# A change to a kernel

A Trainium2 kernel in raw Bass. Each change is traced through the code before it is run; then its result is given, and at the end why.

## The inputs

From the reference program:

~~~python
D_MODEL = 1024
BATCH = 1
SEQ = 512
DEPTH = 2
N_MIXERS = 2
D_FF = 4 * D_MODEL
RMS_EPS = 1e-6
NEG_INF = -1e30
GDN_HEADS = D_MODEL // 128
GDN_DK = 128
GDN_DV = 128
GDN_CONV = 5
GDN_CHUNK = 64
GDN_QKV = GDN_HEADS * (2 * GDN_DK + GDN_DV)
GDN_IN = GDN_QKV + GDN_HEADS * GDN_DV + 4 * GDN_HEADS
DSWA_CONFIGS = ((128, 1), (512, 4), (2048, 16))
DSWA_HEADS_PER_GROUP = 6
DSWA_HEAD_DIM = 64
DSWA_HEADS = len(DSWA_CONFIGS) * DSWA_HEADS_PER_GROUP
DSWA_WIDTH = DSWA_HEADS * DSWA_HEAD_DIM
REL_BUCKETS = 32
REL_MAX_DIST = 1024
N_LAYERS_A = (DEPTH + 1) // 2
N_LAYERS_B = DEPTH // 2
CTX_LEN = 256
GRID_W = 64
N_EVEN = (DEPTH + 1) // 2
N_ODD = DEPTH // 2
EPS = 1e-6
D_FOURIER = D_MODEL // 2
N_FOURIER_GROUPS = 4
FOURIER_GROUP_DIM = D_FOURIER // N_FOURIER_GROUPS
D_HYENA = D_MODEL // 2
HYENA_EMB_DIM = 33
HYENA_BANDS = (HYENA_EMB_DIM - 1) // 2
HYENA_FILTER_WIDTH = 64
HYENA_TARGET = 1e-2
HYENA_FAST_DECAY_PCT = 0.3
HYENA_SLOW_DECAY_PCT = 1.5
MLA_HEADS = 16
def setup_inputs(seed=0):
    out = dict(first_inputs(seed))
    for name, value in second_inputs(seed + 1).items():
        if name != "x":
            out[name + "_2"] = value
    return out
def setup_inputs(seed=0):
    import zlib
    import numpy as np
    out = dict(_drawn_inputs(seed))
    spreads = {}
    factors = {'norm_mix': 2.884,
     'norm_final': 2.813,
     'rel_bias': 7.22,
     'gdn_norm_w': 4.082,
     'ctx_2': 14.773,
     'norm1_2': 8.0,
     'norm2_2': 55.784,
     'b_mod_2': 3.84,
     'ffn_conv_b_2': 200.0,
     'hy_conv_b_2': 30.902,
     'hy_filt_b1_2': 8.0,
     'hy_filt_b2_2': 6.175,
     'hy_filt_b3_2': 5.754,
     'hy_freq_2': 8.0,
     'mla_q_a_norm_2': 200.0,
     'mla_kv_a_norm_2': 200.0,
     'mla_q_norm_2': 200.0,
     'mla_k_norm_2': 200.0,
     'norm_mlp': 5.451}
    for name, (base, spread) in spreads.items():
        noise = np.random.default_rng([zlib.crc32(name.encode()), seed]).standard_normal(out[name].shape)
        drawn = base * np.exp(spread * noise) if base else spread * noise
        out[name] = __import__('jax').numpy.asarray(drawn.astype(out[name].dtype))
    for name, factor in factors.items():
        out[name] = (out[name] * factor).astype(out[name].dtype)
    return out
~~~

## The kernel

This version passes the check below. Parts that the changes do not touch are left out, as marked.

~~~python
from contextlib import ExitStack, contextmanager
import math
import numpy as np
import concourse.bass as bass
from concourse import mybir
F32 = mybir.dt.float32
F32R = mybir.dt.float32r
ALU = mybir.AluOpType
ACT = mybir.ActivationFunctionType
AX = mybir.AxisListType.X
P = 128
T = 512
TC = 256
D = 1024
KD = D // P
# ... lines 16 to 20 left out
NCH = T // CH
# ... lines 22 to 25 left out
GT = HG * E2 // P
DW_TILES = 3 * GT
BUCKETS, MAX_DIST = 32, 1024
FT = 512
# ... lines 30 to 32 left out
QK = NOPE + ROPE
# ... lines 34 to 38 left out
class Order:
    def __init__(self, eng, sem, turn=None, per_turn=0):
        self.eng, self.sem, self.turn, self.per_turn, self.n = eng, sem, turn, per_turn, 0
    def add(self, ins):
        self.n += 1
        return ins.then_inc(self.sem, 1)
    def wait(self):
        self.eng.wait_ge(self.sem, self.n if self.turn is None else self.turn * self.per_turn + self.n)
    def __call__(self, ins):
        self.add(ins)
        self.wait()
# ... lines 50 to 74 left out
        self.next, self.ahead = None, 0
class Core:
# ... lines 77 to 85 left out
        for g, after in zip(gemms, gemms[1:]):
# ... lines 87 to 93 left out
        self.ps = [ctx.enter_context(nc.psum_tensor(f"bank{i}", [P, 512], F32)) for i in range(8)]
# ... lines 95 to 102 left out
    def stage(self, name, *signals):
        nc = self.nc
        with ExitStack() as ctx:
            sems = [ctx.enter_context(nc.semaphore(f"{name}_{s}", num=self.STAGE_SEMS + k))
                    for k, s in enumerate(signals)]
            with nc.Block(name) as block:
                yield (block, *sems)
            nc.all_engine_barrier(sems_to_clear=range(self.STAGE_SEMS, self.STAGE_SEMS + max(1, len(sems))))
# ... lines 111 to 126 left out
        return next(g for g in self.gemms if g.c0 <= c < g.c0 + g.count)
# ... lines 128 to 146 left out
    def split_low(self, pool, g):
        def chunk(n, at, turn):
            slot = (g.s0 + at) % SPLIT
            pool.wait_ge(self.high_ready, n + (g.s0 + 1))
            pool.tensor_tensor(self.low[:, slot, 0:g.floats], self.ring[:, (g.c0 + at) % RING, 0:g.floats],
                               self.high[:, slot, 0:g.floats], ALU.subtract).then_inc(self.low_ready, 1)
        rounds(pool, g.ahead, g.count, RING, chunk)
        if g.next:
# ... lines 155 to 157 left out
            pool.tensor_tensor(self.low[:, slot, 0:after.floats], self.ring[:, after.c0 % RING, 0:after.floats],
                               self.high[:, slot, 0:after.floats], ALU.subtract).then_inc(self.low_ready, 1)
# ... lines 160 to 222 left out
class Norm:
# ... lines 224 to 226 left out
    def __init__(self, core, streams, squares=None):
        self.core, self.streams, self.to = core, streams, squares
# ... lines 229 to 240 left out
    def add_partitions(self, pe, s, sq, n):
        pe.wait_ge(self.added, s + 1)
        pe.matmul(self.core.ps[6 + s][:, 0:n], self.core.ones[:, :], sq[:, 0, :], start=True, stop=True).then_inc(self.summed, 1)
# ... lines 244 to 268 left out
    def vector(self, dve):
        core, HALF = self.core, self.HALF
# ... lines 271 to 277 left out
        def low(out, parts, k):
            dve.wait_ge(self.rounded, done)
            dve.tensor_tensor(parts[1][:, k, :], out[:, k, :], parts[0][:, k, :], ALU.subtract).then_inc(self.parts_ready, 1)
        before = None
# ... lines 282 to 293 left out
class LateNorm(Norm):
    late = True
    def __init__(self, core, x, squares, gain, parts):
        self.core, self.x, self.sq, self.gain, self.parts = core, x, squares, gain, parts
    def high(self, act):
        for k in range(KD):
            act.activation(self.parts[0][:, k, :], self.x[:, k, :], ACT.Copy, scale=self.gain[:, k:k + 1]).then_inc(self.rounded, 1)
    def square(self, act):
        for lo in (0, self.HALF):
# ... lines 303 to 308 left out
    def vector(self, dve):
        order = Order(dve, self.order)
        high, low = self.parts
        for k in range(KD):
            dve.wait_ge(self.rounded, k + 1)
            dve.scalar_tensor_tensor(out=low[:, k, :], in0=self.x[:, k, :], scalar=self.gain[:, k:k + 1], in1=high[:, k, :],
                                     op0=ALU.mult, op1=ALU.subtract).then_inc(self.parts_ready, 1)
# ... lines 316 to 319 left out
    def normed(self, dve):
# ... lines 321 to 323 left out
def load_beside(sp, loads, loaded):
    for dst, src in loads:
        sp.dma_start(dst[:, :] if len(dst.shape) == 2 else dst[:, :, :], src).then_inc(loaded, 16)
def norm_stage(core, name, loads, norm):
    with core.stage(name, "loaded", *Norm.SIGNALS) as (block, loaded, *sems):
        norm.signals(sems)
        @block.sync
        def _(sp):
            load_beside(sp, loads, loaded)
            core.stream_weights(sp, core.sent - RING)
            sp.wait_ge(loaded, 16 * len(loads))
# ... lines 335 to 343 left out
def residual_gemm_stage(core, name, g, streams):
# ... lines 345 to 348 left out
    with ExitStack() as ctx:
        high, low = [core.sb(f"{name}_{part}", [P, 2, KC, WIDE], ctx, F32R) for part in ("high", "low")]
        with core.stage(name, "act_high", "act_low", "summed", "drained") as (block, act_high, act_low, summed, drained):
# ... lines 352 to 426 left out
def tiles_of(t, lo=0, n=T):
    return lambda k, tiles: t[:, bass.ds(k, tiles), lo:lo + n]
def mlp_stages(core, name, up, down, gain):
    with ExitStack() as ctx:
        hid = core.sb(name + "_hidden", [P, FF1 // P, T], ctx)
        with ExitStack() as inner:
# ... lines 433 to 435 left out
            with core.stage(name + "_up", "drained", "rectified", *Norm.SIGNALS) as (block, drained, rectified, *sems):
# ... lines 437 to 463 left out
def gdn_in_stage(core, g, norm, parts, conv, gate_z, loads):
    PAD = CONV // 2
    with ExitStack() as ctx:
# ... lines 467 to 470 left out
        with core.stage("gdn_in", "loaded", "drained", "convolved", "silued", "dve_order", *Norm.SIGNALS) as (
# ... lines 472 to 474 left out
            def _(sp):
                load_beside(sp, loads, loaded)
                core.stream_weights(sp, g.c0 + g.count)
                sp.wait_ge(loaded, 16 * len(loads))
# ... lines 479 to 536 left out
def gdn_gates_stage(core, wab, tri, table):
    with ExitStack() as ctx:
        NC = 2 * H1
        wide = lambda name: core.sb(name, [P, NCH, NC], ctx)
        ab = core.sb("ab", [P, NCH, 2 * NC], ctx)
        u, neg, e, w1, ln, beta, g, Gs, last, eG = [wide("gates_" + n) for n in
            ("u", "abs", "exp", "one_plus", "ln", "beta", "g", "G", "last", "eG")]
        ea = core.sb("exp_a_log", [P, NC], ctx)
        with core.stage("gdn_gates", "projected", "ready", "exped", "summed", "dve_order", "act_order") as (
# ... lines 546 to 550 left out
            def _(pe):
# ... lines 552 to 561 left out
                pe.matmul(ps_last, core.ones[:, :], g[:, :, :], start=True, stop=True).then_inc(summed, 1)
            @block.vector
            def _(dve):
# ... lines 565 to 590 left out
                o.wait()
# ... lines 592 to 602 left out
            def _(act):
# ... lines 604 to 607 left out
                act.activation(beta[:, :, :], ab[:, :, NC:2 * NC], ACT.Exp, scale=-1.0).then_inc(exped, 1)
                act.wait_ge(dve_order, 4)
                act.activation(ln[:, :, :], w1[:, :, :], ACT.Ln).then_inc(exped, 1)
# ... lines 611 to 613 left out
                act.activation(w1[:, :, :], ps_last, ACT.Exp).then_inc(exped, 1)
class ModulationRows:
# ... lines 616 to 620 left out
        self.core, self.g, self.silu, self.columns = core, g, silu, columns
        self.row = core.sb("mod_row", [2, 2, P], ctx)
        self.kept = core.sb("mod_turned", [P, 2 * self.PER_TURN], ctx)
# ... lines 624 to 628 left out
        return next(p for p in range(len(self.PHASES)) if x < sum(self.PHASES[:p + 1]))
# ... lines 630 to 657 left out
    def keep(self, act, i, p):
        lo, hi = sum(self.PHASES[:p]), sum(self.PHASES[:p + 1])
        act.wait_ge(self.mod_turned, i * self.PER_TURN + hi)
        act.activation(self.kept[:, 2 * lo:2 * hi], self.core.ps[self.COLUMN_BANKS[p]][:, 2 * lo:2 * hi], ACT.Copy).then_inc(self.mod_kept, 1)
# ... lines 662 to 664 left out
def gdn_chunks_stage(core, conv, table, tri, negm, level, g_mod, silu, mod_columns):
    G4 = 4
    h4 = lambda t: t.rearrange("p (c n) -> p c n", c=NCH)
    with ExitStack() as ctx:
# ... lines 669 to 682 left out
        ps = core.ps
# ... lines 684 to 694 left out
        with core.stage("gdn_chunks", *names) as (block, *sems):
# ... lines 696 to 704 left out
            def _(pe):
                with pe.Fori(0, PAIRS) as i:
                    for x in range(4):
                        pe.wait_ge(squares, i * 2 + (x // 2 + 1))
                        pe.matmul(ps[x][:, :], core.ones[:, :], sq[:, x, :], start=True, stop=True).then_inc(norm_sums, 1)
# ... lines 710 to 712 left out
                    for n in range(4):
                        pe.wait_ge(qk_ready, i * 2 + 2) if n < 2 else pe.wait_ge(v_staged, i + 1)
                        for c in range(NCH):
                            src = (k if n < 2 else v)[:, n % 2, at(c)]
                            last = pe.transpose(ps[4 + n][:, at(c)], src, core.ident[:, :])
                        last.then_inc(turned, 1)
                    for hh in range(2):
# ... lines 720 to 731 left out
                        for d in range(2):
                            pe.wait_ge(gU_ready, i * 4 + (2 * hh + d + 1))
                            pe.matmul(ps[2 + d][:, :], core.ones[:, :], gU[:, d, :], start=True, stop=True).then_inc(G_wide, 1)
# ... lines 735 to 798 left out
            def _(act):
                with act.Fori(0, PAIRS) as i:
# ... lines 801 to 813 left out
                    for hh in range(2):
                        for d in range(2):
# ... lines 816 to 819 left out
                            act.activation(dec[:, d, :], dec[:, d, :], ACT.Exp, scale=-1.0).then_inc(decays, 1)
# ... lines 821 to 865 left out
            def _(dve):
                dve.sem_inc(pair_done, 1)
                with dve.Fori(0, PAIRS) as i:
# ... lines 869 to 880 left out
                    for hh in range(2):
# ... lines 882 to 899 left out
                        for lv in range(LEVELS):
                            for d in range(2):
                                n = (hh * LEVELS + lv) * 2 + d
                                g = 2 * hh + d
                                if lv == 0:
                                    dve.wait_ge(masked, i * 4 * LEVELS + (n + 1))
                                    dve.tensor_tensor(h4(Tm[:, d, :]), eye, h4(Am[:, d, 0, :]), ALU.subtract).then_inc(tT_ready, 1)
                                    dve.wait_ge(p_sums, i * 4 * LEVELS + (n + 1))
                                    dve.tensor_tensor(h4(Tp[:, g, :]), eye, h4(ps[6 + d][:, :]), ALU.subtract).then_inc(t_ready, 1)
                                    continue
                                dve.wait_ge(p_sums, i * 4 * LEVELS + (n + 1))
                                dve.tensor_tensor(Tp[:, g, :], Tp[:, g, :], ps[6 + d][:, :], ALU.subtract).then_inc(t_ready, 1)
                                if lv < LEVELS - 1:
                                    dve.wait_ge(pT_sums, i * 4 * (LV - 1) + (hh * (LV - 1) + lv - 1) * 2 + d + 1)
                                    dve.tensor_tensor(Tm[:, d, :], Tm[:, d, :], ps[2 + d][:, :], ALU.subtract).then_inc(tT_ready, 1)
                    dve.wait_ge(tok_ready, i * 4 + 4)
                    for s in range(NCH):
                        if s:
# ... lines 918 to 923 left out
                            o.wait()
                        for g in range(G4):
                            c = chunk_of(g % 2, s)
                            src = R[:, at(g)] if s else vtok[:, g // 2, at(c)]
# ... lines 928 to 954 left out
                        if s == NCH // 2 - 1:
                            o.wait()
                    o.add(rows.store(dve, i))
                    o.wait()
                    dve.sem_inc(pair_done, 1)
                    o.end()
def gdn_norm_stage(core, conv, gate_z, pick):
    QUARTERS = 4
    GROUPS = H1 // QUARTERS
    with ExitStack() as ctx:
        inv = core.sb("gdn_norm_inverse", [P, GROUPS, T], ctx)
        with core.stage("gdn_norm", "squared", "summed", "rooted", "inverted", "spread", "scaled") as (
                block, squared, summed, rooted, inverted, spread, scaled):
            @block.scalar
            def _(act):
# ... lines 970 to 973 left out
                for gr in range(GROUPS):
                    act.wait_ge(summed, gr + 1)
                    act.activation(inv[:, gr, :], core.ps[gr][:, :], ACT.Sqrt, scale=1.0 / DK, bias=core.eps[:, 0:1]).then_inc(rooted, 1)
            @block.tensor
            def _(pe):
# ... lines 979 to 984 left out
                for h in range(H1):
# ... lines 986 to 988 left out
                    pe.matmul(core.ps[2 + h % 4][:, :], pick[:, h % QUARTERS, :], inv[:, h // QUARTERS, :], start=True, stop=True).then_inc(spread, 1)
            @block.vector
            def _(dve):
                for gr in range(GROUPS):
                    dve.wait_ge(rooted, gr + 1)
                    dve.reciprocal(inv[:, gr, :], inv[:, gr, :]).then_inc(inverted, 1)
# ... lines 995 to 1003 left out
def window_bias_stage(core, a, bias0, bias12):
    scratch = core.nc.dram_tensor("bias_by_distance", [HG, 8 * P], F32, kind="Internal").ap()
    WIDTHS = (4 * P, 2 * P, 2 * P)
    with ExitStack() as ctx:
# ... lines 1008 to 1016 left out
        with core.stage("window_bias", "loaded", "spread", "masked", "stored", "laid", "flipped", "kept") as (
                block, loaded, spread, masked, stored, laid, flipped, kept):
            @block.sync
            def _(sp):
                for dst, src in ((rel, "rel_table"), (hot, "rel_onehot"), (mask, "window_mask"), (flip, "flip")):
                    sp.dma_start(dst[:, :], a[src]).then_inc(loaded, 16)
# ... lines 1023 to 1030 left out
            def _(pe):
# ... lines 1032 to 1038 left out
                for n, (src, _dst, w) in enumerate(FLIPS):
                    if n >= 4:
                        pe.wait_ge(kept, n - 3)
                    pe.matmul(core.ps[n % 4][:, 0:w], flip[:, :], src, start=True, stop=True).then_inc(flipped, 1)
            @block.scalar
            def _(act):
                for n, (_src, dst, w) in enumerate(FLIPS):
                    act.wait_ge(flipped, n + 1)
                    act.activation(dst, core.ps[n % 4][:, 0:w], ACT.Copy).then_inc(kept, 1)
# ... lines 1048 to 1055 left out
def copy_gemm_stage(core, name, g, norm, parts, dst):
    with core.stage(name, "drained", "copied", *Norm.SIGNALS) as (block, drained, copied, *sems):
# ... lines 1058 to 1081 left out
def windows_stage(core, gi, qkv, bias, maxes, sums):
# ... lines 1083 to 1091 left out
    with ExitStack() as ctx:
# ... lines 1093 to 1096 left out
        ps = core.ps
        names = ("staged", "v_turned", "v_ready", "score_sums", "scored", "maxed", "exped", "p_turned", "pT_ready", "o_sums",
                 "o_ready", "turn_done", "dve_order")
        with core.stage(f"windows{gi}", *names) as (block, staged, v_turned, v_ready, score_sums, scored, maxed, exped,
# ... lines 1101 to 1105 left out
            def _(act):
                with act.Fori(0, GT) as i:
                    act.wait_ge(turn_done, i + 1)
                    for x, dst in enumerate((q2, k2, v2)):
                        src = qkv[:, bass.ds(i + (x * DW_TILES + gi * GT), 1), :].rearrange("p a t -> p (a t)")
                        act.activation(dst[:, :, :], order(src), ACT.Copy).then_inc(staged, 1)
# ... lines 1112 to 1176 left out
            def _(dve):
                dve.sem_inc(turn_done, 1)
                with dve.Fori(0, GT) as i:
# ... lines 1180 to 1211 left out
                    for dst, src in ((maxes, nmax), (sums, den)):
                        o.add(dve.tensor_scalar(dst[:, gi, bass.ds(i * 8, 8)], src[:, :], 1.0, None, ALU.mult))
                    o.wait()
                    dve.sem_inc(turn_done, 1)
                    o.end()
def blend_stage(core, a, qkv, maxes, sums):
    with ExitStack() as ctx:
# ... lines 1219 to 1222 left out
        with core.stage("blend", *names) as (block, loaded, turned, centred, exped, alpha_ready, spread, blended, dve_order):
# ... lines 1224 to 1231 left out
            def _(pe):
                for x, src in enumerate((maxes, sums)):
                    for g in range(3):
                        for b in range(4):
                            last = pe.transpose(core.ps[3 * x + g][0:HG, b * P:(b + 1) * P],
                                                src[:, g, :].rearrange("p (h b) -> p b h", b=4)[:, b, :], core.ident[:, :])
# ... lines 1238 to 1245 left out
            def _(dve):
                o = Order(dve, dve_order)
                for x, dst in enumerate((rows, den)):
                    for g in range(3):
                        dve.wait_ge(turned, 3 * x + g + 1)
                        out = dst[:, g, :]
                        out = out.rearrange("h (r m) -> h r m", r=4) if g == 0 else out.rearrange("h (m r) -> h r m", r=4)
                        o.add(dve.tensor_copy(out, core.ps[3 * x + g][0:HG, :].rearrange("h (r m) -> h r m", r=4)))
                o.wait()
                o(dve.tensor_tensor(top[:, :], rows[:, 0, :], rows[:, 1, :], ALU.min))
                o(dve.tensor_tensor(top[:, :], top[:, :], rows[:, 2, :], ALU.min))
                dve.tensor_tensor(rows[:, :, :], top[:, :].unsqueeze(1).broadcast_to([HG, 3, T]), rows[:, :, :], ALU.subtract) \
# ... lines 1258 to 1263 left out
                dve.tensor_tensor(rows[:, :, :], rows[:, :, :], tot[:, :].unsqueeze(1).broadcast_to([HG, 3, T]), ALU.mult) \
# ... lines 1265 to 1268 left out
def whole(t):
    return t[tuple(slice(None) for _ in t.shape)]
class Modulation:
    def __init__(self, core, layer):
        self.raw = core.sb(f"mod{layer}", [P, 2, 6 * KD])
        self.scale = core.sb(f"mod{layer}_gain", [P, 2, 2, KD])
    def shift(self, half, s):
        return self.raw[:, s, half * 3 * KD:half * 3 * KD + KD]
    def gain(self, half, s):
        return self.scale[:, half, s, :]
    def gate(self, half, s):
        return self.raw[:, s, (half * 3 + 2) * KD:(half * 3 + 3) * KD]
def modulation_stage(core, columns, mods):
    N = 6 * KD
    with core.stage("modulation", "dve_order") as (block, dve_order):
        @block.vector
        def _(dve):
            o = Order(dve, dve_order)
            for layer, mod in enumerate(mods):
                o(dve.tensor_tensor(mod.raw[:, :, :], columns[:, layer * 2 * N:(layer + 1) * 2 * N].rearrange("p (n s) -> p s n", s=2),
                                    core.params("b_mod", layer * N, N).unsqueeze(1).broadcast_to([P, 2, N]), ALU.add))
                for half, norm in enumerate(("norm1", "norm2")):
                    scale = mod.raw[:, :, (half * 3 + 1) * KD:(half * 3 + 2) * KD]
                    dve.scalar_tensor_tensor(out=mod.scale[:, half, :, :], in0=scale, scalar=1.0,
                                             in1=core.params(norm, layer * KD, KD).unsqueeze(1).broadcast_to([P, 2, KD]),
                                             op0=ALU.add, op1=ALU.mult)
BOTH = T + TC
BLOCKS = BOTH // P
JOINT = BOTH + 2
CTX0 = T + 2
STREAMS = ((0, T, 0, T // P), (T, TC, T // P, TC // P))
def zero_edges(dve, padded):
    dve.memset(padded[:, :, 0:1], 0.0)
    dve.memset(padded[:, :, T + 1:T + 3], 0.0)
    return dve.memset(padded[:, :, JOINT + 1:JOINT + 2], 0.0)
def hyena_filter_stage(core, a, Hr, Hi, cs):
    W = 64
    EMB = 33
    TWO_PI = 2.0 * math.pi
    C1 = 6.28125
    C2 = float(np.float32(np.floor((TWO_PI - C1) * 2.0 ** 21) / 2.0 ** 21))
    C3 = TWO_PI - C1 - C2
    MAGIC = 1.5 * 2.0 ** 23
    PI = float(np.nextafter(np.float32(math.pi), np.float32(0)))
    with ExitStack() as ctx:
        sb = lambda name, shape: core.sb("filt_" + name, shape, ctx)
        z, w1, w23, w4 = sb("z", [EMB, BOTH]), sb("w1", [EMB, W]), sb("w23", [W, 2, W]), sb("w4", [W, 2 * FT])
        decay = sb("decay", [P, 2, BLOCKS, FT])
        u, kk, sn = sb("u", [W, BOTH]), sb("turns", [W, BOTH]), sb("sin", [W, BOTH])
        f = sb("taps", [P, 2, BLOCKS, FT])
# ... lines 1319 to 1336 stand in the diff
                    lhs = w1[:, :] if layer == 0 else w23[:, layer - 1, :]
                    src = z if layer == 0 else sn
                    for b, (lo, hi) in enumerate(halves):
# ... lines 1340 to 1345 stand in the diff
                        if n >= 2:
                            pe.wait_ge(tapped, n - 1)
                        pe.matmul(ps[2 + d][:, :], sn[:, b * P:(b + 1) * P], w4[:, d * FT:(d + 1) * FT], start=True, stop=True) \
                          .then_inc(tap_sums, 1)
                n = 0
                for s, (lo, L, b0, nb) in enumerate(STREAMS):
                    for b in range(nb):
                        for d in range(2):
                            n += 1
                            pe.wait_ge(absed, n)
# ... lines 1356 to 1377 stand in the diff
                    if layer:
                        dve.wait_ge(sines, layer)
                    bias = core.params("filt", layer, 1)[0:W]
                    for b, (lo, hi) in enumerate(halves):
                        o.add(dve.tensor_scalar(u[:, lo:hi], ps[b][0:W, 0:hi - lo], bias, freq, ALU.add, ALU.mult))
                    o.wait()
                    o(dve.tensor_scalar(kk[:, :], u[:, :], 1.0 / TWO_PI, MAGIC, ALU.mult, ALU.add))
                    o(dve.tensor_scalar(kk[:, :], kk[:, :], -MAGIC, None, ALU.add))
# ... lines 1386 to 1413 stand in the diff
                    act.wait_ge(reduced, layer + 1)
                    act.activation(sn[:, :], u[:, :], ACT.Sin).then_inc(sines, 1)
                for b in range(BLOCKS):
                    for d in range(2):
                        n = 2 * b + d
                        act.wait_ge(tapped, n + 1)
                        if n >= 2:
                            act.wait_ge(normed, n - 1)
                        act.activation(ab[:, d, :], f[:, d, b, :], ACT.Abs).then_inc(absed, 1)
class Tables:
    loads = 2
    def __init__(self, core, ctx, name, a, key):
        self.long = core.sb(name + "_x", [P, 2, T // P, T], ctx)
        self.short = core.sb(name + "_ctx", [P, 2, TC // P, TC], ctx)
        self.src = a[key + "_x"], a[key + "_ctx"]
    def load(self, eng, sem):
        for dst, src in zip((self.long, self.short), self.src):
            eng.dma_start(dst[:, :, :, :], src).then_inc(sem, 16)
    def rows(self, part, s, b):
        return (self.long, self.short)[s][:, part, b, :]
    def forward(self, part, s, b, ft):
        return self.rows(part, s, b)[:, ft * P:(ft + 1) * P]
def mixer_in_stage(core, g, norm, parts, uh):
    FTILES = FT // P
# ... lines 1438 to 1440 left out
    with ExitStack() as ctx:
        padded = core.sb("hy_padded", [P, 2, JOINT + 2], ctx)
        with core.stage("mixer_in", "drained", "dve_order", "loop_order", *Norm.SIGNALS) as (block, drained, dve_order, loop_order, *sems):
# ... lines 1444 to 1482 left out
def fourier_stage(core, a, tables):
    G = FT // P
    tokens = lambda gr, b: core.h[:, G + gr, b * P:(b + 1) * P] if b < T // P else core.hc[:, G + gr, b * P - T:(b + 1) * P - T]
    with ExitStack() as ctx:
        chan = core.sb("fourier_channels", [P, 2 * P], ctx)
        af = core.sb("fourier_half", [P, 2, BLOCKS, 2 * P], ctx)
        ps = core.ps
        with core.stage("fourier", "loaded", "half_sums", "halved", "sums", "kept") as (block, loaded, half_sums, halved, sums, kept):
# ... lines 1491 to 1495 left out
            def _(pe):
                pe.wait_ge(loaded, 48)
                for gr in range(G + 1):
                    if gr < G:
                        for b in range(BLOCKS):
                            n = gr * BLOCKS + b
# ... lines 1502 to 1505 left out
                    if gr >= 1:
                        pe.wait_ge(halved, gr * BLOCKS)
                        for s, (lo, L, b0, nb) in enumerate(STREAMS):
                            bank = ps[4 + 2 * s + gr % 2][:, 0:L]
                            if gr >= 3:
                                pe.wait_ge(kept, 2 * (gr - 3) + s + 1)
                            for b in range(nb):
                                for part in range(2):
                                    last = pe.matmul(bank, af[:, (gr - 1) % 2, b0 + b, part * P:(part + 1) * P], tables.rows(part, s, b),
                                                     start=b == 0 and part == 0, stop=b == nb - 1 and part == 1)
                            last.then_inc(sums, 1)
            @block.vector
            def _(dve):
                for n in range(G * BLOCKS):
# ... lines 1520 to 1525 left out
            def _(act):
                for gr in range(1, G + 1):
                    for s, (lo, L, b0, nb) in enumerate(STREAMS):
                        act.wait_ge(sums, 2 * (gr - 1) + s + 1)
                        act.activation((core.h, core.hc)[s][:, gr - 1, :], ps[4 + 2 * s + gr % 2][:, 0:L], ACT.Copy).then_inc(kept, 1)
def hyena_stage(core, a, uh, Hr, Hi, cs, inverse, ptok):
# ... lines 1532 to 1534 left out
    with ExitStack() as ctx:
        t2 = core.sb("hy_products", [P, 2, FT], ctx)
        t4 = [t2[:, 0, :], t2[:, 1, :], core.rstd[:, 0, :], core.rstd[:, 1, :]]
        ps = core.ps
        with core.stage("hyena", "loaded", "gated", "turned", "ptok_ready", "spectra", "products", "y_sums", "scaled", "dve_order") as (
# ... lines 1540 to 1545 left out
            def _(pe):
# ... lines 1547 to 1556 left out
                pe.wait_ge(ptok_ready, BLOCKS)
# ... lines 1558 to 1568 left out
                pe.wait_ge(products, BLOCKS)
# ... lines 1570 to 1586 left out
            def _(dve):
                o = Order(dve, dve_order)
                dve.tensor_tensor(uh[:, 2 * G:3 * G, :], uh[:, 2 * G:3 * G, :], uh[:, G:2 * G, :], ALU.mult).then_inc(gated, 1)
                for n in range(BLOCKS):
# ... lines 1591 to 1594 left out
                    o.wait()
# ... lines 1596 to 1609 left out
def ffn_stages(core, layer, up, down, mod, with_ctx):
# ... lines 1611 to 1617 left out
    with ExitStack() as ctx:
        hid = core.sb(f"ffn{layer}_hidden", [P, FDT, BOTH if with_ctx else T], ctx)
        with ExitStack() as inner:
# ... lines 1621 to 1625 left out
            with core.stage(f"ffn{layer}_up", "gate_drained", "value_drained", "convolved", "silued", "gated", "dve_order", "loop_order", *Norm.SIGNALS) as (
# ... lines 1627 to 1652 left out
                def _(dve):
# ... lines 1654 to 1658 left out
                    def pair(m, o, j):
# ... lines 1660 to 1663 left out
                        o.wait()
# ... lines 1665 to 1673 left out
                        for s in streams:
                            dst = hid[:, bass.ts(m, 1), s * T:s * T + tokens[s]].rearrange("p a t -> p (a t)")
# ... lines 1676 to 1686 left out
def mla_in_stage(core, g, norm, parts, at):
    with core.stage("mla_in", "drained", "dve_order", *Norm.SIGNALS) as (block, drained, dve_order, *sems):
# ... lines 1689 to 1711 left out
def mla_latent_norms_stage(core, at, qa, ckv):
    with ExitStack() as ctx:
        sq = core.sb("mla_squares", [P, 3, BOTH], ctx)
        std = core.sb("mla_std", [P, 2, BOTH], ctx)
        with core.stage("mla_norms", "squared", "summed", "rooted", "dve_order") as (block, squared, summed, rooted, dve_order):
            @block.scalar
            def _(act):
# ... lines 1719 to 1722 left out
                act.activation(std[:, 1, T:BOTH], core.ps[2][:, 0:TC], ACT.Sqrt, scale=1.0 / KR, bias=core.eps[:, 0:1]).then_inc(rooted, 1)
            @block.tensor
            def _(pe):
# ... lines 1726 to 1729 left out
                pe.matmul(core.ps[2][:, 0:TC], core.ones[:, :], sq[:, 2, T:BOTH], start=True, stop=True).then_inc(summed, 1)
# ... lines 1731 to 1741 left out
def mla_values_stage(core, g, ckv, v):
    with core.stage("mla_values", "summed", "kept") as (block, summed, kept):
# ... lines 1744 to 1747 left out
        def _(pe):
            w = core.raw_chunk(pe, g, 0, 0)
            for b in range(BLOCKS):
                for half in range(2):
                    n = 2 * b + half
                    if n >= 4:
                        pe.wait_ge(kept, n - 3)
# ... lines 1755 to 1759 left out
        def _(act):
            for n in range(2 * BLOCKS):
# ... lines 1762 to 1765 left out
                act.activation(v[:, n // 2, (n % 2) * 512:(n % 2 + 1) * 512], core.ps[n % 4][:, :], ACT.Copy).then_inc(kept, 1)
KEY_BANKS = ((0, T), (T, BOTH - T))
def mla_qk_stage(core, a, g, at, qa, ckv, q, k, pick):
    with ExitStack() as ctx:
# ... lines 1770 to 1773 left out
        sq, inv = sb("qk_squares", [QK, T + BOTH]), sb("qk_inverse", [QK, T])
        turn = sb("qk_turned", [QK, 2, T])
        ps = core.ps
        GROUPS = ((0, T), (T, T), (2 * T, BOTH - T))
# ... lines 1778 to 1781 left out
        with core.stage("mla_qk", *names) as (block, loaded, prepared, raw_copied, squared, norm_sums, rooted, inverted, spread,
# ... lines 1783 to 1789 left out
            def _(sp):
                for dst, src in ((rope, "rope"), (swap, "rope_swap")):
                    sp.dma_start(whole(dst), a[src]).then_inc(loaded, 16)
                core.stream_weights(sp, g.c0 + g.count)
            @block.tensor
            def _(pe):
                pe.wait_ge(prepared, 1)
                def project(n, at_, turn_):
                    if at_ >= 1:
                        pe.wait_ge(raw_copied, n)
                    w = core.plain_chunk(pe, g, at_, turn_)
# ... lines 1801 to 1805 left out
                def spread_norms(n):
                    pe.wait_ge(inverted, n + 1)
                    pe.wait_ge(turned, n + 1)
                    for gr, (lo, width) in enumerate(GROUPS):
                        last = pe.matmul(ps[3 + gr][0:QK, 0:width], pick[0:QK, gr, 0:QK], inv[:, 0:width], start=True, stop=True)
                    last.then_inc(spread, 1)
                def sum_squares(n, at_):
                    pe.wait_ge(squared, n + 1)
                    if at_ >= 1:
                        pe.wait_ge(rooted, n)
                    for gr, (lo, width) in enumerate(GROUPS):
                        last = pe.matmul(SUMS[32 * gr:32 * gr + 32, 0:width], core.ones[0:QK, 0:32], sq[:, lo:lo + width],
                                         start=True, stop=True)
                    last.then_inc(norm_sums, 1)
                def swap_pairs(n, at_):
                    pe.wait_ge(raw_copied, n + 1)
                    if at_ >= 1:
# ... lines 1823 to 1825 left out
                def step(n, at_, turn_):
                    project(n, at_, turn_)
                    if at_ >= 1:
                        spread_norms(n + -1)
                    sum_squares(n, at_)
                    swap_pairs(n, at_)
# ... lines 1832 to 1836 left out
            def _(act):
                act.activation(sq[NOPE:QK, T:T + BOTH], rotary_key, ACT.Square)
                def step(n, at_, turn_):
                    core.tile_sums(act, g, n)
                    if at_ >= 1:
                        act.wait_ge(norm_sums, n)
                    for (dst, bank, rows), (lo, width) in zip(products(n), GROUPS):
                        last = act.activation(sq[0:rows, lo:lo + width], bank, ACT.Square)
                    last.then_inc(squared, 1)
                    for dst, bank, rows in products(n):
                        act.activation(dst, bank, ACT.Copy)
                    act.activation(head(k, n, 0, BOTH, slice(NOPE, QK)), rotary_key, ACT.Copy).then_inc(raw_copied, 1)
                    act.wait_ge(norm_sums, n + 1)
                    if at_ >= 1:
                        act.wait_ge(spread, n)
                    act.activation(inv[:, :], SUMS[0:QK, :], ACT.Sqrt, scale=1.0 / QK, bias=core.eps[0:QK, 0:1]).then_inc(rooted, 1)
                for n in range(RING):
                    step(n, n, 0)
                rounds(act, RING, HEADS, RING, step)
            @block.vector
            def _(dve):
                dve.memset(SUMS[64:QK, TC:T], 1.0)
                dve.wait_ge(loaded, 32)
                for t, gain in zip(swap_gain, GAINS):
                    last = dve.tensor_scalar(t[:, :], swap[:, :], core.params(gain)[0:QK], None, ALU.mult)
                last.then_inc(prepared, 1)
                def scale(n):
                    dve.wait_ge(spread, n + 1)
                    dve.wait_ge(added, n + 1)
                    dve.tensor_tensor(head(q, n), head(q, n), ps[3][0:QK, :], ALU.mult)
                    dve.tensor_tensor(head(k, n), head(k, n), ps[4][0:QK, :], ALU.mult)
                    context = head(k, n, T, TC)
# ... lines 1869 to 1878 stand in the diff
                    last.then_inc(turned, 1)
                    for t, gain in zip((q, k), GAINS):
                        dve.scalar_tensor_tensor(out=head(t, n), in0=head(t, n), scalar=core.params(gain)[0:QK], in1=rope[:, 0, :],
                                                 op0=ALU.mult, op1=ALU.mult).then_inc(dve_order, 1)
                    dve.wait_ge(turned, n + 1)
                    dve.wait_ge(dve_order, n * PER_HEAD + 2)
                    for x, t in enumerate((q, k)):
                        last = dve.tensor_tensor(head(t, n), head(t, n), turn[:, x, :], ALU.add)
                    last.then_inc(added, 1)
                for n in range(RING):
                    step(n, n, 0)
                rounds(dve, RING, HEADS, RING, step)
                scale(HEADS - 1)
def mla_attend_stage(core, q, k, v, spare, spare_q, spare_sums):
    QB = T // P
    ROW = QK
    flat = spare.rearrange("p a t -> p (a t)")
    EXPS = 3
    SLOTS = 4
    with ExitStack() as ctx:
# ... lines 1899 to 1902 left out
        vs = flat[:, EXPS * T:EXPS * T + 2 * BLOCKS * P].rearrange("p (s b m) -> p s b m", s=2, b=BLOCKS)
# ... lines 1904 to 1907 left out
        ps = core.ps
        names = ("staged0", "staged1", "staged2", "staged3", "prepared", "rounded", "score_sums", "maxed", "rows_turned", "row_ready", "v_ready", "t_sums", "exped",
                 "weighted", "sums_ready", "o_ready", "dve_order")
        with core.stage("mla_attend", *names) as (block, staged0, staged1, staged2, staged3, prepared, rounded, score_sums, maxed, rows_turned, row_ready, v_ready,
# ... lines 1912 to 1922 left out
            def _(sp):
                core.stream_weights(sp, core.sent - RING)
                def stage(n, at, turn):
                    s = at % SLOTS
                    if at >= SLOTS:
                        sp.wait_ge(weighted, n * BLOCKS + (1 - SLOTS) * BLOCKS)
                    sp.dma_start(qs[0:QK, s, :], q[0:QK, bass.ts(n, 1), :].rearrange("p a t -> p (a t)")).then_inc(staged[s], 16)
                    sp.dma_start(ks[0:QK, s, :], k[0:QK, bass.ts(n, 1), :].rearrange("p a t -> p (a t)")).then_inc(staged[s], 16)
                for n in range(SLOTS):
                    stage(n, n, 0)
                rounds(sp, SLOTS, HEADS, SLOTS, stage)
            @block.gpsimd
            def _(pool):
                def round_head(n, at, turn):
# ... lines 1937 to 1940 left out
                    for dst, src in ((qr, qs), (kr, ks)):
                        last = pool.tensor_tensor(dst[:, at % 2, :], src[0:QK, s, :], core.ones[0:QK, 0:1].broadcast_to([QK, dst.shape[-1]]), ALU.mult)
# ... lines 1943 to 1947 left out
            def _(pe):
                pe.wait_ge(prepared, 1)
                def step(n, at, turn):
# ... lines 1951 to 1954 left out
                    for x in range(BLOCKS + 1):
# ... lines 1956 to 1964 left out
                        if values_too and x < BLOCKS:
                            if x == 0:
                                pe.wait_ge(row_ready, n)
                            if at >= 2 or x >= 2:
                                pe.wait_ge(exped, n * BLOCKS + (x - 1 - BLOCKS))
# ... lines 1970 to 1976 left out
                        if values_too and x >= 1:
# ... lines 1978 to 1981 left out
                            pe.wait_ge(exped, n * BLOCKS + (x - BLOCKS))
# ... lines 1983 to 1987 left out
            def _(act):
# ... lines 1989 to 1992 left out
                def step(n, at, turn):
                    s, b = at % 2, (at - 1) % 2
                    if at < HEADS:
                        if at >= 2:
                            act.wait_ge(weighted, n * BLOCKS + -BLOCKS)
                        act.activation(vs[:, s, :, values(s)], v[:, :, bass.ts(n, VD)], ACT.Copy).then_inc(v_ready, 1)
                    if at >= 1:
                        for x in range(BLOCKS):
                            act.wait_ge(t_sums, n * BLOCKS + (x + 1 - BLOCKS))
                            if at >= 2 or x >= EXPS:
                                act.wait_ge(weighted, n * BLOCKS + (x + 1 - EXPS - BLOCKS))
                            act.activation(exps[:, x % EXPS, :], ps[4 + x % 2][:, :], ACT.Exp, scale=QK ** -0.5).then_inc(exped, 1)
# ... lines 2005 to 2008 left out
                    if at >= 1:
                        act.wait_ge(weighted, n * BLOCKS)
# ... lines 2011 to 2015 left out
            def _(dve):
# ... lines 2017 to 2029 left out
                def step(n, at, turn):
                    o = Order(dve, dve_order, n, PER_HEAD)
                    if at < HEADS:
                        if at >= 1:
                            dve.wait_ge(rows_turned, n)
                        for x in range(QB):
# ... lines 2036 to 2038 left out
                            o.wait()
# ... lines 2040 to 2068 left out
def lay_params(a):
    taps = lambda w: np.ascontiguousarray(np.moveaxis(w.reshape(w.shape[0], -1, P), (0, 1, 2), (2, 1, 0))).reshape(P, -1)
    cols = dict(
        mix=lay_columns(a["norm_mix"]), mlp=lay_columns(a["norm_mlp"]), final=lay_columns(a["norm_final"]),
# ... lines 2073 to 2114 left out
    for tag, L in (("x", T), ("ctx", TC)):
# ... lines 2116 to 2135 left out
def rope_constants():
    q4 = ROPE // 4
    t = np.arange(T)
    inv = np.float32(10000.0) ** (-np.arange(q4, dtype=np.float32) / np.float32(q4))
# ... lines 2140 to 2144 left out
        for lo in range(2):
# ... lines 2146 to 2166 left out
        core = Core(nc, ctx, list(gemm.values()))
        x = core.x = core.sb("x", [P, KD, T])
        core.rstd = core.sb("rstd", [P, 2, T])
        core.ones, core.ident, core.eps = core.sb("ones", [P, P]), core.sb("ident", [P, P]), core.sb("eps", [P, 1])
        par = core.sb("params", [P, PARAM_COLS])
        core.params = lambda name, lo=0, n=None: par[:, PARAM_AT[name] + lo:PARAM_AT[name] + (PARAMS[name] if n is None else lo + n)]
# ... lines 2173 to 2293 left out
def arrays_of(a):
# ... lines 2295 to 2301 left out
    return dict(
# ... lines 2303 to 2312 left out
        filter_w1=a["hy_filt_w1_2"][0], filter_w4=a["hy_filt_w4_2"][0],
        filter_w23=np.ascontiguousarray(np.stack([a["hy_filt_w2_2"][0], a["hy_filt_w3_2"][0]], 1)),
# ... lines 2315 to 2331 left out
~~~

## The check

Each version is built for the chip and then run in the instruction-level simulator with its race detector on. The run must end, and the outputs must be finite and agree with the reference within bounds. A version can fail by a data race, a semaphore race, a deadlock, NaN or inf, wrong values, a read of memory that it has not written, or a refusal by the build. The simulator fills memory that was never written with NaN and refuses most reads of bytes that still belong to an earlier tile.

## Change 1, to the kernel above

~~~diff
--- before.py
+++ after.py
@@ -1319,18 +1319,21 @@
         ab = sb("abs", [P, 2, FT])
         rn = sb("inv_sum", [P, 2, FT])
         ps = core.ps
-        names = ("loaded", "mlp_sums", "reduced", "sines", "tap_sums", "tapped", "absed", "normed", "mixed", "spectrum", "kept", "dve_order")
-        with core.stage("filter", *names) as (block, loaded, mlp_sums, reduced, sines, tap_sums, tapped, absed, normed,
+        SPECTRUM = (ps[6], ps[7], ps[0], ps[1])
+        names = ("mlp_loaded", "loaded", "mlp_sums", "reduced", "sines", "tap_sums", "tapped", "absed", "normed", "mixed", "spectrum", "kept", "dve_order")
+        with core.stage("filter", *names) as (block, mlp_loaded, loaded, mlp_sums, reduced, sines, tap_sums, tapped, absed, normed,
                                               mixed, spectrum, kept, dve_order):
             halves = ((0, T), (T, BOTH))
             @block.sync
             def _(sp):
-                for dst, src in ((z, "filter_z"), (w1, "filter_w1"), (w23, "filter_w23"), (w4, "filter_w4"), (decay, "filter_decay")):
+                for dst, src in ((z, "filter_z"), (w1, "filter_w1"), (w23, "filter_w23")):
+                    sp.dma_start(whole(dst), a[src]).then_inc(mlp_loaded, 16)
+                for dst, src in ((w4, "filter_w4"), (decay, "filter_decay")):
                     sp.dma_start(whole(dst), a[src]).then_inc(loaded, 16)
                 cs.load(sp, loaded)
             @block.tensor
             def _(pe):
-                pe.wait_ge(loaded, 16 * (5 + cs.loads))
+                pe.wait_ge(mlp_loaded, 16 * 3)
                 for layer in range(3):
                     if layer:
                         pe.wait_ge(sines, layer)
@@ -1340,6 +1343,7 @@
                         last = pe.matmul(ps[b][0:W, 0:hi - lo], lhs, src[:, lo:hi], start=True, stop=True)
                     last.then_inc(mlp_sums, 1)
                 pe.wait_ge(sines, 3)
+                pe.wait_ge(loaded, 16 * (2 + cs.loads))
                 for b in range(BLOCKS):
                     for d in range(2):
                         n = 2 * b + d
@@ -1356,22 +1360,21 @@
                             last = pe.matmul(ps[4 + s][:, :], core.ones[:, :], ab[:, d, :], start=b == 0 and d == 0,
                                              stop=b == nb - 1 and d == 1)
                             last.then_inc(normed, 1)
-                pe.wait_ge(mixed, 2)
                 n = 0
                 for s, (lo, L, b0, nb) in enumerate(STREAMS):
+                    pe.wait_ge(mixed, b0 + nb)
                     for ft in range(nb):
                         for part in range(2):
-                            if n >= 2:
-                                pe.wait_ge(kept, n - 1)
+                            if n >= len(SPECTRUM):
+                                pe.wait_ge(kept, n - len(SPECTRUM) + 1)
                             for b in range(nb):
-                                last = pe.matmul(ps[6 + part][:, :], cs.forward(part, s, b, ft), f[:, part, b0 + b, :],
+                                last = pe.matmul(SPECTRUM[n % len(SPECTRUM)][:, :], cs.forward(part, s, b, ft), f[:, part, b0 + b, :],
                                                  start=b == 0, stop=b == nb - 1)
                             last.then_inc(spectrum, 1)
                             n += 1
             @block.vector
             def _(dve):
                 o = Order(dve, dve_order)
-                dve.wait_ge(loaded, 16 * (5 + cs.loads))
                 freq = core.params("filt", 3, 1)[0:W]
                 for layer in range(3):
                     dve.wait_ge(mlp_sums, layer + 1)
@@ -1386,28 +1389,28 @@
                     for c in (C1, C2, C3):
                         o(dve.scalar_tensor_tensor(out=u[:, :], in0=kk[:, :], scalar=-c, in1=u[:, :], op0=ALU.mult, op1=ALU.add))
                     dve.tensor_scalar(u[:, :], u[:, :], PI, -PI, ALU.min, ALU.max).then_inc(reduced, 1)
+                dve.wait_ge(loaded, 16 * (2 + cs.loads))
+                def mix(b):
+                    fw, bw = f[:, 0, b, :], f[:, 1, b, :]
+                    dve.wait_ge(absed, 2 * b + 2)
+                    o(dve.tensor_tensor(fw, fw, bw, ALU.add))
+                    dve.scalar_tensor_tensor(out=bw, in0=bw, scalar=2.0, in1=fw, op0=ALU.mult, op1=ALU.subtract).then_inc(mixed, 1)
                 for b in range(BLOCKS):
                     for d in range(2):
                         dve.wait_ge(tap_sums, 2 * b + d + 1)
                         dve.tensor_tensor(f[:, d, b, :], ps[2 + d][:, :], decay[:, d, b, :], ALU.mult).then_inc(tapped, 1)
+                    if b:
+                        mix(b - 1)
+                mix(BLOCKS - 1)
+                n = 0
                 for s, (lo, L, b0, nb) in enumerate(STREAMS):
                     dve.wait_ge(normed, 2 * (b0 + nb))
                     o(dve.reciprocal(rn[:, s, :], ps[4 + s][:, :]))
-                    inv = rn[:, s, :].unsqueeze(1).broadcast_to([P, nb, FT])
-                    fw, bw = f[:, 0, b0:b0 + nb, :], f[:, 1, b0:b0 + nb, :]
-                    for t in (fw, bw):
-                        o.add(dve.tensor_tensor(t, t, inv, ALU.mult))
-                    o.wait()
-                    o(dve.tensor_tensor(fw, fw, bw, ALU.add))
-                    o(dve.tensor_scalar(bw, bw, 2.0, None, ALU.mult))
-                    dve.tensor_tensor(bw, bw, fw, ALU.subtract).then_inc(mixed, 1)
-                n = 0
-                for s, (lo, L, b0, nb) in enumerate(STREAMS):
                     for ft in range(nb):
                         for part, dst in enumerate((Hr, Hi)):
+                            dve.wait_ge(spectrum, n + 1)
+                            dve.tensor_tensor(dst[:, b0 + ft, :], SPECTRUM[n % len(SPECTRUM)][:, :], rn[:, s, :], ALU.mult).then_inc(kept, 1)
                             n += 1
-                            dve.wait_ge(spectrum, n)
-                            dve.tensor_copy(dst[:, b0 + ft, :], ps[6 + part][:, :]).then_inc(kept, 1)
             @block.scalar
             def _(act):
                 for layer in range(3):
@@ -1869,10 +1872,10 @@
                     dve.scalar_tensor_tensor(out=context, in0=ps[5][0:QK, 0:TC], scalar=core.params("k_n")[0:QK], in1=context,
                                              op0=ALU.mult, op1=ALU.mult).then_inc(dve_order, 1)
                 def step(n, at_, turn_):
+                    if at_ >= 1:
+                        scale(n + -1)
                     dve.wait_ge(rooted, n + 1)
                     dve.reciprocal(inv[:, :], inv[:, :]).then_inc(inverted, 1)
-                    if at_ >= 1:
-                        scale(n + -1)
                     dve.wait_ge(swapped, n + 1)
                     for x, bank in enumerate(SWAPPED):
                         last = dve.tensor_tensor(turn[:, x, :], bank[0:QK, :], rope[:, 1, :], ALU.mult)
~~~

### Trace

1. Hunks in order, without judgement.
 - Names and banks: adds `mlp_loaded` (13 names now) and `SPECTRUM = (ps[6], ps[7], ps[0], ps[1])`.
 - Sync: `z`, `w1`, `w23` raise `mlp_loaded`; `w4`, `decay` and the `cs` tables raise `loaded`.
 - PE: first wait becomes `mlp_loaded` 48; `loaded` `16 * (2 + cs.loads)` is waited before the tap loop.
 - PE spectrum: `wait_ge(mixed, 2)` becomes `wait_ge(mixed, b0 + nb)` per stream; four banks rotate; the `kept` distance becomes 4.
 - DVE: the starting wait on `loaded` moves after the three layers; `mix(b)` is threaded through the tap loop; normalising by `rn` moves to the evacuation into `Hr`, `Hi`.
 - `mla_qk`: `scale(n + -1)` moves ahead of the wait on `rooted` and the reciprocal of `inv`.

2. Loads. Three DMAs raise `mlp_loaded` to 48 and PE waits for 48, the full sum. `Tables.loads = 2`, so `loaded` ends at 64 and `16 * (2 + cs.loads)` is 64. Both waits ask for the complete total, so partial increments of several DMAs in flight cannot satisfy them. The Trainium skill's DMA page says that only the full count means that all data landed, and these counts are full.

3. Who reads the loaded tiles? Layer matmuls read `z`, `w1`, `w23` after 48. The DVE layer code reads `ps[b]` after `mlp_sums`, and parameters, none of them loaded here. `decay` is first read in the tap loop, after `dve.wait_ge(loaded, ...)`. `w4` is first read by the tap matmuls, after PE's wait of 64. The `cs` tables come later on the same engine. This place closes.

4. Banks of `SPECTRUM`. `ps[0]` and `ps[1]` held the layer sums; their last readers are the DVE `tensor_scalar` pair of layer 2, which `o.wait()` completes before the operations leading to `reduced` 3 and `sines` 3. PE waits `sines` 3 before the taps. Taps use `ps[2]`, `ps[3]`; norms use `ps[4]`, `ps[5]`. The reuse at n = 4 waits `kept` 1, the evacuation of n = 0; at n = 5 it waits `kept` 2. The rotation closes.

5. New DVE operands. `mix` uses SBUF tiles with an immediate 2.0. The evacuation has one PSUM input and one SBUF input, so the limit of one PSUM tensor input is kept. Shapes are [128, 512] on all sides. Algebra: `fw = f + b`, `bw = 2b - (f + b) = b - f`, as before; multiplying by the per-column inverse after the matmul over tokens is linear, provided that `rn` is equal on every partition, which the all-ones-shaped norm matmul is meant to give. No shape or legality fault is found here.

6. Does `mix` overwrite `f` before ACT has read it? `mix(b)` waits `absed` 2b+2, which covers both `d` of block b. ACT reads `f[:, d, b, :]` just before raising it. The overwrite is ordered. The same wait raises the next question: can `absed` get that far while DVE still owes taps?

7. The producers, quoted. ACT, for n = 2b+d:
 `act.wait_ge(tapped, n + 1)`, then `if n >= 2: act.wait_ge(normed, n - 1)`, then Abs raising `absed`.
 `normed` is raised only by PE's loop that starts with `n = 0` and `pe.wait_ge(absed, n)`. By its indentation that loop stands after the whole tap loop `for b in range(BLOCKS): for d in range(2)`, not inside it. The tap loop has `if n >= 2: pe.wait_ge(tapped, n - 1)`. BLOCKS = 768 / 128 = 6, so there are 12 taps, n = 0 to 11.

8. The loops by hand.
 - PE taps n = 0, 1 need nothing: `tap_sums` 2.
 - DVE b = 0: `tapped` 1, 2. No `mix`.
 - PE n = 2 needs `tapped` 1, n = 3 needs 2: `tap_sums` 4.
 - DVE b = 1: `tapped` 3, 4. Then `mix(0)` waits `absed` 2.
 - ACT n = 0, 1: no `normed` wait, `absed` 2. `mix(0)` runs, `mixed` 1.
 - PE n = 4 needs `tapped` 3, n = 5 needs 4: `tap_sums` 6.
 - DVE b = 2: `tapped` 5, 6. Then `mix(1)` waits `absed` 4.
 - PE n = 6 needs `tapped` 5, n = 7 needs 6: `tap_sums` 8.
 - PE n = 8 needs `tapped` 7.
 - ACT n = 2: `tapped` 3 is met, then `normed` 1 is awaited.

9. State there: `tapped` 6, `absed` 2, `normed` 0, `tap_sums` 8. DVE waits `absed` 4, which only ACT raises. ACT waits `normed` 1, which only PE's norm loop raises. PE waits `tapped` 7 inside the tap loop, which only DVE raises, after `mix(1)`. Each engine's stream is in order, so none can skip past its wait. The cycle is closed and no timing avoids it.

10. Can another increment break it? The stage semaphores are named per signal; `normed` appears as an increment only at `last.then_inc(normed, 1)` and `absed` only at the Abs. The `ab` tile has two slots, `[P, 2, FT]`, which is why ACT needs `normed` from n = 2. Before the change DVE ran all 12 taps with no wait on `absed`, so PE left the tap loop and the norms began; that freedom is what the change removes.

11. `mla_qk`, briefly. `scale(n-1)` waits `spread` n and `added` n. `spread` n comes from PE `spread_norms(n-1)` in step n, which needs `inverted` n and `turned` n, both raised in DVE step n-1. ACT's Sqrt n waits `spread` n too, so the move adds no cycle. `dve_order` still has n scales plus 2n gains before the two of step n: with the three increments per head, `n * PER_HEAD + 2` still fits. `scale` does not touch `inv`. This place closes.

12. Weighing. Loads, bank rotation, algebra and the `mla_qk` reorder show no fault. The `mix` inside the tap loop gives a certain wait cycle among DVE, ACT and PE at the third block, on every schedule, before any spectrum work. The forecast is a hang in the filter stage.

Verdict before the run: it deadlocks (chance of passing: 2 in 100).

### Result

The version deadlocked.

~~~text
DeadlockException: Deadlock detected!
simulate(): machine quiescent with 53 timeline(s) still parked — deadlock:
  core 0 I-7562: parked on SemWait { wait: SyncWait { sync_type: semaphore, id: 176, ant_name: Some("filter_tapped"), wait_mode: sem_ge_imm, wait_value: Some(7), wait_reg: None }, receive_overhead_ns: 29 }
  core 0 I-7710: parked on SemWait { wait: SyncWait { sync_type: semaphore, id: 177, ant_name: Some("filter_absed"), wait_mode: sem_ge_imm, wait_value: Some(4), wait_reg: None }, receive_overhead_ns: 7 }
[cut]
~~~

## Trying a fix

Steps 8 and 9 found it: `filter_tapped` 7 is PE's tap wait at n = 8, and `filter_absed` 4 is DVE's wait in `mix(1)`. The cut output leaves ACT's wait for `normed` unseen. All taps must precede any `mix`; moving the calls leaves PE and ACT untouched.

~~~diff
--- before.py
+++ after.py
@@ -1400,7 +1400,6 @@
                         dve.wait_ge(tap_sums, 2 * b + d + 1)
                         dve.tensor_tensor(f[:, d, b, :], ps[2 + d][:, :], decay[:, d, b, :], ALU.mult).then_inc(tapped, 1)
-                    if b:
-                        mix(b - 1)
-                mix(BLOCKS - 1)
+                for b in range(BLOCKS):
+                    mix(b)
                 n = 0
                 for s, (lo, L, b0, nb) in enumerate(STREAMS):
~~~

DVE now raises `tapped` to 12 without waiting for `absed`, so PE leaves its tap loop and raises `normed`, ACT reaches `absed` 12, and each `mix(b)` runs. `mixed` still ends at 6, with 4 for the first stream. No tile or semaphore is added. The remaining risk is a second fault hidden by the hang, in the four-bank spectrum, the late normalisation or the `mla_qk` reorder; their counts recount cleanly. Chance of passing: 90 in 100.

The patched version passed the check.

The run confirms that the wait cycle is gone; the patched version was not run on a chip. The patch cures the fault and gives up the threading of `mix` through the tap loop. "All taps must precede any `mix`" is too strong: `mix(0)` needs `absed` 2, which ACT raises without `normed`. PE's norm loop is another place to mend: its matmuls for block b - 1 could follow the taps of block b.

## Why change 1 failed

The rule comes from the code: each engine waits in its own stream order, so a wait placed ahead of work that its own producers need can never be met. Before the change DVE issued all 12 taps without waiting on `absed`, which protected the same PE and ACT lines. The Trainium skill's page on debugging hangs lists unsatisfiable semaphore waits as a cause, so a chip would hang too (not run).

The trace in hindsight. The forecast was right. Step 9 decided it, on the counts of step 8, and both hold.

Step 5 rests on left-out lines for the contents of `core.ones`, and step 11 for the value of `PER_HEAD` and parts of `mla_qk`. The patched version keeps the load split, the `SPECTRUM` rotation, the late scaling by `rn` and the `mla_qk` reorder, and passes, which settles those doubts for this check, though no run tested any of these hunks alone. No second fault showed.

To carry over. When a consumer step is interleaved into one engine's producer loop, check that every engine feeding its wait, directly or through another engine, can reach that count without work that the waiting engine issues only later: a two-slot buffer whose freeing increments come only after another engine's whole loop can close a cycle, as here at the third block.
